# A change to a kernel

A Trainium2 kernel in raw Bass. Each change is traced through the code before it is run; then its result is given, and at the end why.

## The inputs

From the reference program:

~~~python
D_MODEL = 1024
BATCH = 1
SEQ = 256
DEPTH = 2
HEAD_DIM = 64
ATTN_Q_HEADS = D_MODEL // (2 * HEAD_DIM)
ATTN_KV_HEADS = max(1, ATTN_Q_HEADS // 4)
RET_HEADS = D_MODEL // (2 * HEAD_DIM)
ATTN_WIDTH = ATTN_Q_HEADS * HEAD_DIM
KV_WIDTH = ATTN_KV_HEADS * HEAD_DIM
RET_WIDTH = RET_HEADS * HEAD_DIM
MIX_WIDTH = ATTN_WIDTH + RET_WIDTH
IN_SPLITS = (ATTN_WIDTH,
             ATTN_WIDTH + KV_WIDTH,
             ATTN_WIDTH + 2 * KV_WIDTH,
             ATTN_WIDTH + 2 * KV_WIDTH + RET_WIDTH,
             ATTN_WIDTH + 2 * KV_WIDTH + 2 * RET_WIDTH,
             ATTN_WIDTH + 2 * KV_WIDTH + 3 * RET_WIDTH)
IN_WIDTH = ATTN_WIDTH + 2 * KV_WIDTH + 4 * RET_WIDTH
WINDOW = 128
ATTN_BLOCK = 128
RET_CHUNK = 128
ROPE_THETA = 10000.0
RET_THETA = 10000.0
D_FF = ((8 * D_MODEL // 3 + 127) // 128) * 128
LN_EPS = 1e-5
GN_EPS = 1e-6
DEEPNORM_ALPHA = (2 * DEPTH) ** 0.25
DEEPNORM_BETA = (8 * DEPTH) ** -0.25
A_HEADS = 6
A_NOPE = 64
A_ROPE = 32
A_V = 64
def setup_inputs(seed=0):
    out = dict(first_inputs(seed))
    for name, value in second_inputs(seed + 1).items():
        if name != "x":
            out[name + "_2"] = value
    return out
def setup_inputs(seed=0):
    import zlib
    import numpy as np
    out = dict(_drawn_inputs(seed))
    spreads = {}
    factors = {'attn_sinks': 8.0, 'b_ada_2': 5.918, 'q_norm_g_2': 8.0, 'kv_norm_g_2': 8.0}
    for name, (base, spread) in spreads.items():
        noise = np.random.default_rng([zlib.crc32(name.encode()), seed]).standard_normal(out[name].shape)
        drawn = base * np.exp(spread * noise) if base else spread * noise
        out[name] = __import__('jax').numpy.asarray(drawn.astype(out[name].dtype))
    for name, factor in factors.items():
        out[name] = (out[name] * factor).astype(out[name].dtype)
    return out
~~~

## The kernel

This version passes the check below. Parts that the changes do not touch are left out, as marked.

~~~python
import math
from contextlib import ExitStack
import numpy as np
import concourse.bass as bass
from concourse import mybir
F32 = mybir.dt.float32
F32R = mybir.dt.float32r
ALU = mybir.AluOpType
ACT = mybir.ActivationFunctionType
AX_X = mybir.AxisListType.X
P = 128
S = 256
TT = S // P
D = 1024
KT = D // P
HD = 64
DEPTH = 2
F = 2816
FU = 256
ROUNDS = F // FU
TAIL = 4
UNIT = KT * FU
HALF = 512
ALPHA = (2 * DEPTH) ** 0.25
LN_EPS = 1e-5
GN_EPS = 1e-6
RMS_EPS = 1e-6
NEG = -1e30
TAKEN = -3e38
TOPK = min(256, S // 4)
TOPK_PARTS = 4
A_TILE, B_TILE = 0, 1
ATTN1_HEADS, KV1_HEADS, RET_HEADS = 8, 2, 8
QA, KA, VA, QR, KR, VR, GR = 0, 512, 640, 768, 1280, 1792, 2304
IN1 = 2816
A_HEADS, A_NOPE, A_ROPE, B_HEADS, C_HEADS, IDX_HEADS = 6, 64, 32, 6, 4, 8
A_HD = A_NOPE + A_ROPE
CQ, CKV, KROPE, QB, KB, VB, QC, KC, VC, QI, KI, WI, GATE = (
    0, 768, 1024, 1056, 1440, 1824, 2208, 2464, 2720, 2976, 3488, 3552, 3560)
Q_LORA, KV_LORA = 768, 256
R_CQ, R_CKV = 0, 768
R_QA, R_VA = 0, 576
R_VB, R_KR, R_WI = 1024, 1408, 1440
R_VC = 1448
R_ROW = 1704
C_QI, C_KI, C_QKB, C_QKC = 0, 4, 5, 11
C_TILES = 15
MOD = 3 * D
MOD_CHUNKS = 16
MOD_STEPS = MOD_CHUNKS // 2
MOD_W = MOD // MOD_CHUNKS
STAGES = [("ffn", 0, 1), ("mix1", 0, 2), ("ffn", 0, 3), ("ffn", 1, 1), ("mix1", 1, 2), ("ffn", 1, 3),
          ("mix2", 0, 0), ("mix2", 1, 0)]
FIRST2, LAST = 6, 7
KIND = [k for k, _, _ in STAGES]
LAYER = [l for _, l, _ in STAGES]
STEPS = {"W": [(0, (0, 1, 2, 3)), (1, (0, 1)), (1, (2, 3))],
         "B": [(0, (0, 1, 2)), (1, (0, 1)), (1, (2,))],
         "A": [(0, (0, 1, 2)), (1, (0, 1)), (1, (2,))],
         "C": [(0, (0, 1)), (1, (0, 1))]}
RET_STEPS = [(0, 0), (0, 1), (1, 1)]
IDX_STEPS = [(0, (0, 1, 2, 3)), (1, (0, 1)), (1, (2, 3))]
GROUP_HEADS = {"W": 8, "A": 6, "B": 6, "C": 4}
GROUP_COL = {"W": 0, "A": 0, "B": 384, "C": 768}
YPARTS = {"mix1": [(0, 1, 2, 3), (4, 5, 6, 7)], "mix2": [(0, 1, 2), (3, 4, 5), (6, 7)]}
BLOCKS = {"mix1": {"KV": ([("KV", 0)], 0, 256, (4, 4), (0, 256)),
                   "QA": ([("QA", 0), ("QA", 1)], 0, 512, (5, 1), (0, 0)),
                   "QR": ([("QR", 0), ("QR", 1)], 0, 512, (0, 5), (0, 0)),
                   "KR": ([("KR", 0), ("KR", 1)], 0, 512, (4, 5), (0, 0)),
                   "VR": ([("VR", 0), ("VR", 1)], 0, 512, (4, 5), (0, 0)),
                   "GR": ([("GR", 0), ("GR", 1)], 0, 512, (4, 5), (0, 0))},
          "mix2": {"L0": ([("L0", 0), ("L0", 1)], 0, 512, (4, 0), (0, 0)),
                   "L1": ([("L1", 0), ("L1", 1)], 0, 512, (5, 1), (0, 0)),
                   "VBX": ([("VBX", 0), ("VBX", 1)], 0, 424, (5, 4), (0, 0)),
                   "UQ0": ([("UQ", 0)], 0, 288, (4, 5), (0, 0)),
                   "UQ1": ([("UQ", 1)], 0, 288, (4, 5), (0, 0)),
                   "UK": ([("UKV", 0)], 0, 384, (4, 5), (0, 0)),
                   "UV": ([("UKV", 0)], 384, 384, (4, 5), (0, 0)),
                   "VC": ([("VC", 0)], 0, 256, (4, 5), (0, 0))}}
TURNED = {("QB", 0): (4, C_QKB, 2), ("QB", 1): (5, C_QKB + 2, 2), ("QB", 2): (4, C_QKB + 4, 2),
          ("QI", 0): (5, C_QI, 2), ("QI", 1): (4, C_QI + 2, 2), ("KI", 0): (5, C_KI, 1),
          ("QC", 0): (4, C_QKC, 2), ("QC", 1): (5, C_QKC + 2, 2),
# ... lines 83 to 114 left out
FIRST_UNITS, FIRST_KS = 2, 4
def xt(s, i):
    return [("xt", s, i, h) for h in range(2)]
# ... lines 118 to 151 left out
def row(s, name, i):
    return [("row", s, name, i, h) for h in range(len(BLOCKS[KIND[s]][name][0]))]
# ... lines 154 to 191 left out
def listed(order, s):
    def part(w):
        return tuple(part(v) for v in w.split("/")) if "/" in w else int(w) if w.isdigit() else w
    jobs = []
    for w in order.split():
        to = s + (w[0] == "+")
        if to < len(KIND):
            kind, *rest = w.lstrip("+").split(":")
            jobs.append((kind, to, *(part(v) for v in rest)))
    return jobs
def mix1_jobs(s):
    return listed(MIX1_ORDER, s)
def mix2_jobs(s):
    return listed(MIX2_ORDER, s) + ([("gains", s + 1)] if s < LAST else [])
JOBS = []
# ... lines 207 to 222 left out
def columns_of(job):
    kind, s = job[:2]
    ks, width, _ = unit_shape(*unit_of(job))
    if kind == "row":
        return ks * BLOCKS[KIND[s]][job[2]][2]
    return ks * width * (2 if kind == "T" else 1)
def uses(jobs):
    units, first, last, streamed = [], {}, {}, [0]
    for j, job in enumerate(jobs):
        got = unit_of(job)
        if got is not None:
            if got not in first:
                first[got] = j
                units.append(got)
            last[got] = j
        streamed.append(streamed[-1] + (columns_of(job) if got is not None else 0))
    assert [last[u] for u in units] == sorted(last[u] for u in units), "units are given back in order"
    return units, first, last, streamed
SLOTS = 5
SPLIT_BEHIND = 5 * 1024
SBUF_FIRST, SLOTS_AT, SBUF_END = 8320, 9216, 229368
IDLE_START, IDLE_FIRST = 8, 4
def with_splits(jobs):
    units, first, last, streamed = uses(jobs)
    placed, places, at = set(jobs), [[] for _ in jobs], 0
# ... lines 248 to 261 left out
JOBS = with_splits(JOBS)
UNITS, FIRST_USE, LAST_USE, _ = uses(JOBS)
NUMBER = {u: n for n, u in enumerate(UNITS)}
for kind_ in ("hi", "lo"):
    assert [q[1:] for q in JOBS if q[0] == kind_] == [(*u, h) for u in UNITS[FIRST_UNITS:] for h in range(2)], "split in order"
SLOT = [n % SLOTS for n in range(len(UNITS))]
AFTER = [n - SLOTS if n >= SLOTS else None for n in range(len(UNITS))]
LANDINGS = []
for n_, u_ in enumerate(UNITS):
    before = [LANDINGS[m] for m in range(n_) if SLOT[m] == SLOT[n_]]
    LANDINGS.append((before[-1] if before else 0) + (16 * len(unit_shape(*u_)[2]) if n_ >= FIRST_UNITS else 0))
def gu_bank(s, r, i):
    return 4 + (r if s > 0 and r < 2 else i)
class Counts:
    def __init__(self):
        self.total, self.value = {}, {}
    def add(self, name, key, n=1):
        self.total[name] = self.total.get(name, 0) + n
        self.value[name, key] = self.total[name]
    def so_far(self, name):
        return self.total.get(name, 0)
COUNT = Counts()
TURN = {}
BANK_BEFORE = {}
SCORES_BEFORE = {}
STEP_BEFORE = {}
BUFFER, BUFFER_BEFORE = {}, {}
READ_BEFORE = {}
ENDS = {}
def turn_banks_of(job):
    kind, s = job[:2]
    return {"xt": ((job[-1] + (job[2] if s == 0 else 0)) % 2 if kind == "xt" else 0,), "ht": (0,), "spread": (1,), "tr": (0, 1), "turn": (0, 1),
            "trret": (job[-1] % 2,) if kind == "trret" else (), "trlat": (job[-1] % 2,) if kind == "trlat" else (),
            "trA": (job[-1] % 2,) if kind == "trA" else (),
            "ycols": ((job[2] + job[3]) % 2,) if kind == "ycols" and KIND[s] == "mix1" and job[3] == 1 else ()}.get(kind, ())
# ... lines 297 to 299 left out
    for j, job in enumerate(JOBS):
# ... lines 301 to 413 left out
at = COUNT.value
# ... lines 415 to 425 left out
        at = T1_DECAY + (h % 2 * 4 + h // 2) * 256
        tab1[:, at:at + 256] = np.where(col >= row, np.exp((col - row) * log_gamma[h]), 0.0) * HD ** -0.5
    pos = np.arange(S, dtype=np.float64)[:, None]
    def rotation(freqs):
        ang = (pos.astype(np.float32) * freqs.astype(np.float32)[None, :]).astype(np.float64)
        both = np.concatenate([np.cos(ang), np.sin(ang)], axis=1)
        return both.reshape(TT, P, -1).transpose(1, 0, 2).reshape(P, -1)
# ... lines 433 to 439 left out
        at = T2_B + (h % 2 * 3 + h // 2) * 256
        tab2[:, at:at + 256] = np.where(times > 0, log_times - slopes[h] * back, NEG)
    for h in range(C_HEADS):
        at = T2_C + (h % 2 * 2 + h // 2) * 256
        tab2[:, at:at + 256] = np.where(back >= 0, -slopes[B_HEADS + h] * back, NEG)
    tab2[:, T2_ROPE:T2] = rotation(10000.0 ** (-np.arange(0, A_ROPE, 2) / A_ROPE))
    return tab1.astype(np.float32), tab2.astype(np.float32), np.eye(P, dtype=np.float32)
def head_of(group, pair, half):
    return pair + 4 * half if group == "W" else 2 * pair + half
class Steps:
    def __init__(self, eng, sem, marks):
        self.eng, self.sem, self.marks, self.n = eng, sem, marks, 0
    def wait(self, instruction):
        instruction.then_inc(self.sem, 1)
        self.n += 1
        self.eng.wait_ge(self.sem, self.n)
    def settle(self):
        self.eng.sem_inc(self.marks, 1)
def build(nc, t, out):
    with ExitStack() as ctx:
        place = [SBUF_FIRST]
        def sb(name, shape, dt=F32, offset=None):
            size = 4 * math.prod(shape[1:])
            if offset is None:
                offset = place[0]
                place[0] += size
                assert place[0] <= SBUF_END, (name, place[0])
            return nc.alloc_sbuf_tensor_at(name, shape, dt, offset=offset), offset
        def sem(name):
            return ctx.enter_context(nc.semaphore(name))
# ... lines 470 to 476 left out
        y, _ = sb("y", [P, TT, D])
        col_hi, _ = sb("col_hi", [P, KT, S], F32R)
        col_lo, _ = sb("col_lo", [P, KT, S], F32R)
        lat_hi, lat_at = sb("lat_hi", [P, KT, S], F32R)
        lat_lo, _ = sb("lat_lo", [P, KT, S], F32R)
        arena, _ = sb("arena", [P, 10880])
        att, _ = sb("att", [P, 3, 2, HALF])
        table, _ = sb("table", [P, max(T1, T2)])
        ident, _ = sb("ident", [P, P])
        ones, _ = sb("ones", [P, P])
        norm_g, _ = sb("norm_g", [P, D])
        norm_b, _ = sb("norm_b", [P, D])
        mod, _ = sb("mod", [P, MOD])
        small, _ = sb("small", [P, 62])
        prob_t = att[:, 2, :, :]
        h_rows = att[:, 0:2, :, :].rearrange("p t a b -> p t (a b)")
        silu_rows = arena[:, 0:512].rearrange("p (a n) -> p a n", a=2)
        hidden = arena[:, 512:1536].rearrange("p (r t n) -> p r t n", r=2, t=TT)
        rows1 = arena[:, 0:TT * IN1].rearrange("p (t n) -> p t n", t=TT)
        o = TT * IN1
        q1_t = arena[:, o:o + 1024].rearrange("p (j s) -> p j s", j=4)
        k1_t = arena[:, o + 1024:o + 1280]
        qr_t = arena[:, o + 1280:o + 2304].rearrange("p (j s) -> p j s", j=4)
        kr_t = arena[:, o + 2304:o + 3328].rearrange("p (j s) -> p j s", j=4)
        rot_tmp = arena[:, o + 3328:o + 3840]
        square = arena[:, o + 3840:o + 4352]
        decayed = mod[:, :].rearrange("p (q f j s) -> p q f j s", q=3, f=2, j=4)
        rows2 = arena[:, 0:TT * R_ROW].rearrange("p (t n) -> p t n", t=TT)
        o = TT * R_ROW + KT * S
        cols2 = arena[:, o:o + C_TILES * S].rearrange("p (j s) -> p j s", j=C_TILES)
        ka = arena[:, o:o + TT * A_HEADS * A_HD].rearrange("p (t h d) -> p t h d", t=TT, h=A_HEADS)
        o += C_TILES * S
        idx_score = arena[:, o:o + 512].rearrange("p (t s) -> p t s", t=TT)
        not_taken = arena[:, o + 512:o + 1024].rearrange("p (t s) -> p t s", t=TT)
        rope_tmp = arena[:, o + 1024:o + 1536]
        gate_t = arena[:, TT * R_ROW:TT * R_ROW + KT * S].rearrange("p (k s) -> p k s", k=KT)
        lat_f, _ = sb("lat_rows", [P, 2, KT * S], F32, lat_at)
        qa_t = lat_f[:, 0, 0:A_HEADS * S].rearrange("p (h s) -> p h s", h=A_HEADS)
        ka_t = lat_f[:, 1, 0:A_HEADS * S].rearrange("p (h s) -> p h s", h=A_HEADS)
        lat_spare = lat_f[:, :, A_HEADS * S:KT * S]
        ada_w = mod[:, 0:KT * MOD_W].rearrange("p (k n) -> p k n", k=KT)
        ada_sum = mod[:, KT * MOD_W:(KT + 1) * MOD_W]
        ada_row = mod[0:1, (KT + 1) * MOD_W:(KT + 2) * MOD_W]
        ada_bias = mod[0:1, (KT + 2) * MOD_W:(KT + 3) * MOD_W]
        mod_rows = nc.dram_tensor("mod_rows", (DEPTH, MOD), F32, kind="Internal").ap()
        gain_gate = mod[:, 2 * D:3 * D]
        def shift_scale(s):
            return table[:, 0:2 * D] if s == FIRST2 else mod[:, 0:2 * D]
        room = [[few_first, 0], [small, 0]]
        def few(n):
            place_ = next(v for v in room if v[1] + n <= v[0].shape[1])
            place_[1] += n
            return place_[0][:, place_[1] - n:place_[1]]
        stats = few(TT * 12).rearrange("p (t a b) -> p t a b", t=TT, a=2)
        gn_sum = few(TT * 8).rearrange("p (t h) -> p t h", t=TT)
        gn_var = few(TT * 8).rearrange("p (t h) -> p t h", t=TT)
        gn_rstd = few(TT * 8).rearrange("p (t h) -> p t h", t=TT)
        lat_var = few(TT * 2).rearrange("p (t a) -> p t a", t=TT)
        lat_rstd = few(TT * 2).rearrange("p (t a) -> p t a", t=TT)
        row_max = few(TT * 8).rearrange("p (t h) -> p t h", t=TT)
        neg_max = {g: few(TT * 8).rearrange("p (t h) -> p t h", t=TT) for g in "ABC"}
        row_sum = {g: few(TT * 8).rearrange("p (t h) -> p t h", t=TT) for g in "ABC"}
        neg_max["W"], row_sum["W"] = neg_max["A"], row_sum["A"]
        row_inv = few(TT * 8).rearrange("p (t h) -> p t h", t=TT)
        sink_e = few(TT * 8).rearrange("p (t h) -> p t h", t=TT)
        sinks = few(8)
        top8 = few(8)
        idx_w = few(TT * 8).rearrange("p (t h) -> p t h", t=TT)
        c_raw = few(KT)
        c_silu = few(KT)
        minus_half = few(8)
        mean_var = few(TT * 2).rearrange("p (t a) -> p t a", t=TT)
        rstd = few(TT)
        ps = ctx.enter_context(nc.psum_tensor("ps", [P, 8, HALF], F32))
        landed = [sem(f"w_landed{j}") for j in range(SLOTS)]
        hi_ready, lo_ready, used = sem("w_hi_ready"), sem("w_lo_ready"), sem("w_used")
        turned, free = [sem("turned0"), sem("turned1")], [sem("free0"), sem("free1")]
        (group_done, silu_done, hidden_done, copied, hi_part, scores, score_free, maxed, probs, mixed, read_out,
         weighed, y_cols, ret_mixed, half_sum, var_ready, rstd_ready, h_ready, x_ready, y_ready, rope_done, rotated, idx_w_ready,
         idx_summed, rope_a_done, rope_k_done, squares, latent, folded, mod_summed, mod_row) = (
            sem(n) for n in ("group_done", "silu_done", "hidden_done", "copied", "hi_part", "scores", "score_free", "maxed",
                             "probs", "mixed", "read_out", "weighed", "y_cols", "ret_mixed", "half_sum", "var_ready", "rstd_ready",
# ... lines 559 to 564 left out
        params_in, sinks_in, gains_in, mod_in, gate_in, chunk_in, bias_in, mod_stored = (
            sem(n) for n in ("norm_params_landed", "sinks_landed", "latent_gains_landed", "shift_scale_landed",
                             "gate_landed", "ada_chunk_landed", "ada_bias_landed", "mod_stored"))
# ... lines 568 to 571 left out
        def half_of(tile, n, h):
            ks, width, _ = unit_shape(*UNITS[n])
            whole = tile[:, 0:ks * width].rearrange("p (k n) -> p k n", k=ks)
            if UNITS[n][1][0] in ("down", "out"):
                return whole[:, :, h * HALF:(h + 1) * HALF]
            return whole[:, h * ks // 2:(h + 1) * ks // 2, :]
        def bank(b, n=HALF):
            return ps[:, b, 0:n]
        def by_pair(tile, t_, group, pairs):
            if group == "W":
                v = tile[:, t_, :].rearrange("p (f j) -> p f j", f=2)
            else:
                v = tile[:, t_, :].rearrange("p (j f) -> p f j", f=2)
            return v[:, :, pairs[0]:pairs[-1] + 1]
        def sink_of(pairs):
            return sinks.rearrange("p (f j) -> p f j", f=2)[:, :, pairs[0]:pairs[-1] + 1]
        def sum_banks(s, i):
            return {("ffn", 0): 0, ("ffn", 1): 2}.get((KIND[s], i), (4, 0)[i])
        block = ctx.enter_context(nc.Block())
        @block.sync
        def _(sp):
            def x_load(i, h):
                cols = slice(h * HALF, (h + 1) * HALF)
                sp.dma_start(x[:, i, cols], t["x"][0, i * P:(i + 1) * P, cols]).then_inc(x_in[i][h], 16)
            def first_load(p):
                n, k = divmod(p, FIRST_KS)
                dst = raw[n][:, k * HALF:(k + 1) * HALF].rearrange("p (a f) -> p a f", a=2)
                row = n * HALF + k * P
                src = t["ffn1_w_gu"][0, row:row + P, :].rearrange("p (a f) -> p a f", a=2)[:, :, 0:FU]
                sp.dma_start(dst, src).then_inc(first_in[p], 16)
# ... lines 602 to 630 left out
            for i in range(TT):
                for hf in range(2):
                    cols = slice(hf * HALF, (hf + 1) * HALF)
                    sp.wait_ge(x_ready, at["x_ready", (LAST + 1, i, hf)])
                    sp.sem_inc(s_marks, 1)
                    sp.dma_start(out[0, i * P:(i + 1) * P, cols], x[:, i, cols]).then_inc(out_landed, 16)
            sp.wait_ge(out_landed, 2 * 16 * TT)
        @block.tensor
        def _(pe):
            in_tile = set()
            def three(dst, a_hi, a_lo, b_hi, b_lo, start, stop):
                pe.matmul(dst, a_hi, b_hi, start=start, stop=False)
                pe.matmul(dst, a_hi, b_lo, start=False, stop=False)
                return pe.matmul(dst, a_lo, b_hi, start=False, stop=stop)
            def keep_warm(times, b):
                for _ in range(times):
                    pe.matmul(bank(b, P), ones[:, :], ones[:, :], start=True, stop=True)
            def parts_of(n):
                ks, width, _ = unit_shape(*UNITS[n])
                return [w[SLOT[n]][:, 0:ks * width].rearrange("p (k n) -> p k n", k=ks) for w in (w_hi, w_lo)]
            def unit_ready(n, j, h):
                if FIRST_USE[UNITS[n]] == j and n >= FIRST_UNITS:
                    pe.wait_ge(lo_ready, 2 * (n - FIRST_UNITS) + h + 1)
            def tile_ready(s, i, hf):
                if (s, i, hf) not in in_tile:
                    in_tile.add((s, i, hf))
                    b, n = TURN["xt", s, i, hf][0]
                    pe.wait_ge(free[b], n + 1)
            def bank_ready(group):
                if BANK_BEFORE[group] is not None:
                    name, value = BANK_BEFORE[group]
                    pe.wait_ge({"hidden": hidden_done, "copied": copied}[name], value)
            def signal_end(last, n, j, group):
                if LAST_USE[UNITS[n]] == j:
                    last.then_inc(used, 1)
                elif group in ENDS:
                    last.then_inc(group_done, 1)
            def rows_by(n, j, group, i, dst, a_hi, a_lo, kts, cols, start, stop):
                hi, lo = parts_of(n)
                tok = slice(i * P, (i + 1) * P)
# ... lines 671 to 695 left out
            def turn(job, which, tiles):
                b, n = TURN[job][which]
                if n > 0:
                    pe.wait_ge(free[b], n)
                for src, c in tiles:
                    width = math.prod(src.shape[1:])
                    last = pe.transpose(ps[0:width, 6 + b, c:c + P], src, ident[:, :])
                last.then_inc(turned[b], 1)
            def turns_done(job):
                for b, n in TURN[job]:
                    pe.wait_ge(free[b], n + 1)
            def scores_free(job):
                if SCORES_BEFORE[job]:
                    pe.wait_ge(score_free, SCORES_BEFORE[job])
# ... lines 710 to 712 left out
            for j, job in enumerate(JOBS):
                kind, s = job[:2]
                got = unit_of(job)
                if got is not None:
                    n = NUMBER[got]
                    unit_ready(n, j, 0)
                if kind == "xt":
                    i, hf = job[2:]
                    src = h_rows if KIND[s] == "mix2" else x
                    if s == 0:
                        pe.wait_ge(x_in[i][hf], 16)
                    elif KIND[s] == "mix2":
                        pe.wait_ge(h_ready, at["h_ready", (s, i, hf)])
                    else:
                        pe.wait_ge(x_ready, at["x_ready", (s, i, hf)])
                    turn(job, 0, [(src[:, i, (4 * hf + k) * P:(4 * hf + k + 1) * P], k * P) for k in range(4)])
                elif kind == "gu":
                    r, i, h = job[2:]
                    if h == 0:
                        bank_ready((s, r, i))
                    b = gu_bank(s, r, i)
                    rows_by(n, j, (s, r, i), i, bank(b), col_hi, col_lo, range(4 * h, 4 * h + 4), slice(0, 512), h == 0, h == 1)
                elif kind == "ht":
                    r = job[2]
                    pe.wait_ge(hidden_done, at["hidden", (s, r, 1)])
                    turn(job, 0, [(hidden[:, r % 2, i, f * P:(f + 1) * P], f * S + i * P) for f in range(2) for i in range(TT)])
                elif kind == "spread":
                    b, m = TURN[job][0]
                    pe.wait_ge(mod_summed, at["modsum", ("modsum", s, job[2])])
                    pe.wait_ge(free[b], m)
                    pe.matmul(bank(7, MOD_W), ones[:, :], ada_sum, start=True, stop=True).then_inc(turned[b], 1)
                elif kind == "down":
                    r, i = job[2:]
                    turns_done(("ht", s, r))
                    q = 2 * (r % 4)
                    wide(n, j, s, ("down", r), i, lat_hi, lat_lo, (q, q + 1), r == 0, r == ROUNDS - 1)
                elif kind == "T":
                    name = got[1]
                    b, _, tiles = TURNED[name]
                    bank_ready((s, name, None))
                    hi, lo = parts_of(n)
                    for c in range(tiles):
                        for k in range(KT):
                            if c == 0 and k == KT // 2:
                                unit_ready(n, j, 1)
                            last = three(ps[:, b, c * S:(c + 1) * S], hi[:, k, c * P:(c + 1) * P], lo[:, k, c * P:(c + 1) * P],
                                         col_hi[:, k, :], col_lo[:, k, :], k == 0, k == KT - 1)
                    last.then_inc(used, 1)
                elif kind == "row":
                    name, i, h = job[2:]
                    units, c0, width, banks, places = BLOCKS[KIND[s]][name]
                    if h == 0:
                        bank_ready((s, name, i))
                    if name == "UQ0":
                        for hf in range(2):
                            turns_done(("trlat", s, i, hf))
                    ks = unit_shape(*got)[0]
                    src, first = {"UQ": (("lat"), 0), "UK": ("lat", 6), "UV": ("lat", 6)}.get(name[:2], ("col", ks * h))
                    a_hi, a_lo = (lat_hi, lat_lo) if src == "lat" else (col_hi, col_lo)
                    rows_by(n, j, (s, name, i), i, ps[:, banks[i], places[i]:places[i] + width], a_hi, a_lo,
                            range(first, first + ks), slice(c0, c0 + width), h == 0, h == len(units) - 1)
                elif kind == "tr":
# ... lines 775 to 917 left out
                    def ready(h):
                        if o_ == 0 and i == 0:
                            bank_ready((s, "out", 0, h))
                        if o_ == 0 and i == 1 and h == 0:
                            pe.wait_ge(score_free, SCORES_BEFORE[job])
                    wide(n, j, s, ("out", o_), i, lat_hi, lat_lo, (2 * o_, 2 * o_ + 1), o_ == 0, o_ == 3, ready)
        @block.scalar
        def _(act):
            def split(n, h):
                j = SLOT[n]
                if h == 0:
                    act.wait_ge(landed[j], LANDINGS[n])
                act.activation(half_of(w_hi[j], n, h), half_of(raw[j], n, h), ACT.Copy).then_inc(hi_ready, 1)
            def turn_wait(job, which=0):
                b, n = TURN[job][which]
                act.wait_ge(turned[b], n + 1)
                return b
            def turn_copy(job, dst, src_n, which=0, rows=P):
                b = turn_wait(job, which)
                act.activation(dst, ps[0:rows, 6 + b, 0:src_n], ACT.Copy).then_inc(free[b], 1)
            def group_end(group):
                name, value = ENDS[group]
                act.wait_ge(ends[name], value)
            def first_split(p):
                n, k = divmod(p, FIRST_KS)
                act.wait_ge(first_in[p], 16)
                piece = slice(k * HALF, (k + 1) * HALF)
                act.activation(w_hi[n][:, piece], raw[n][:, piece], ACT.Copy).then_inc(first_hi, 1)
            for j, job in enumerate(JOBS):
# ... lines 947 to 951 left out
                elif kind == "xt":
                    i, hf = job[2:]
                    b = turn_wait(job)
                    act.activation(col_hi[:, 4 * hf:4 * hf + 4, i * P:(i + 1) * P],
                                   bank(6 + b).rearrange("p (k s) -> p k s", k=4), ACT.Copy).then_inc(hi_part, 1)
                    if (s, i, hf) == (0, 1, 1):
                        act.wait_ge(c_in, 16)
# ... lines 959 to 972 left out
                elif kind == "T":
# ... lines 974 to 977 left out
                    act.activation(dst[:, first:first + tiles, :],
                                   bank(b, tiles * S).rearrange("p (t n) -> p t n", t=tiles), func).then_inc(copied, 1)
                elif kind == "row" and job[4] == len(BLOCKS[KIND[s]][job[2]][0]) - 1:
                    name, i, _ = job[2:]
# ... lines 982 to 1004 left out
                elif kind == "idx":
# ... lines 1006 to 1010 left out
                    else:
                        for b, n in TURN[("turn",) + before[1:]]:
                            act.wait_ge(turned[b], n + 1)
                    prob = att[:, BUFFER[job], :, :]
                    n = len(pairs) * (i + 1) * P
                    for half in range(2):
                        act.wait_ge(scores, SCORES_BEFORE[job] + half + 1)
                        act.activation(prob[:, half, 0:n], bank(half, n), ACT.Relu).then_inc(score_free, 1)
                elif kind == "score":
                    group, m = job[2:]
# ... lines 1021 to 1050 left out
                elif kind == "trlat":
                    i, hf = job[2:]
                    b = turn_wait(job)
                    act.activation(lat_hi[:, 4 * hf:4 * hf + 4, i * P:(i + 1) * P],
                                   bank(6 + b).rearrange("p (k s) -> p k s", k=4), ACT.Copy).then_inc(hi_part, 1)
                elif kind == "trA":
                    g = job[2]
# ... lines 1058 to 1061 left out
                elif kind == "attn":
                    i = job[2]
                    act.wait_ge(mixed, at["mixed", (s, "W", 2 * i)])
                    act.activation(y[:, i, 0:HALF], bank(2 + i), ACT.Copy).then_inc(read_out, 1)
                elif kind == "mix" and job[2] != "W" and job[3] in (0, len(STEPS[job[2]]) - 1):
                    group, m = job[2:]
                    i, c, n = STEPS[group][m][0], GROUP_COL[group], GROUP_HEADS[group] * HD
                    act.wait_ge(x_ready, at["x_ready", (s, i, 1)])
                    act.wait_ge(mixed, at["mixed", job[1:]])
                    act.activation(y[:, i, c:c + n], bank(2 + i, n), ACT.Copy).then_inc(read_out, 1)
                elif kind == "ycols":
                    i, part = job[2:]
                    tiles = YPARTS[KIND[s]][part]
                    if TURN[job]:
                        src = bank(6 + turn_wait(job), len(tiles) * P)
                    else:
                        src = y[:, i, tiles[0] * P:(tiles[-1] + 1) * P]
# ... lines 1079 to 1085 left out
        def _(dve):
            steps = Steps(dve, v_steps, v_marks)
            tt, stt, ts = dve.tensor_tensor, dve.scalar_tensor_tensor, dve.tensor_scalar
            def split(n, h):
                j = SLOT[n]
                dve.wait_ge(hi_ready, 2 * (n - FIRST_UNITS) + h + 1)
                tt(half_of(w_lo[j], n, h), half_of(raw[j], n, h), half_of(w_hi[j], n, h).bitcast(F32), ALU.subtract)\
                    .then_inc(lo_ready, 1)
            def first_split(p):
                n, k = divmod(p, FIRST_KS)
                dve.wait_ge(first_hi, p + 1)
                piece = slice(k * HALF, (k + 1) * HALF)
                tt(w_lo[n][:, piece], raw[n][:, piece], w_hi[n][:, piece].bitcast(F32), ALU.subtract).then_inc(first_lo, 1)
            def lo_part(key, src, hi, lo, b):
                dve.wait_ge(hi_part, at["hi_part", key])
                tt(lo, src, hi.bitcast(F32), ALU.subtract).then_inc(free[b], 1)
            def norm(s, i):
                name, value = ENDS["sums", s, i]
                b = sum_banks(s, i)
                halves = [slice(h * HALF, (h + 1) * HALF) for h in range(2)]
                for h, cols in enumerate(halves):
# ... lines 1107 to 1111 left out
                    if KIND[s] == "mix2":
                        if i == 0 and h == 0:
                            dve.wait_ge(gate_in, at["gateload", ("gateload", s)])
                        steps.wait(stt(y[:, i, cols], gain_gate[:, cols], 1.0, total, ALU.add, ALU.mult))
                        total = y[:, i, cols]
                    steps.wait(stt(y[:, i, cols], x[:, i, cols], ALPHA, total, ALU.mult, ALU.add))
                    last = dve.bn_stats(stats[:, i, h, :], y[:, i, cols])
                    if h == 1:
                        steps.wait(last)
                steps.settle()
                steps.wait(dve.bn_aggr(mean_var[:, i, :], stats[:, i, :, :]))
                ts(mean_var[:, i, 1:2], mean_var[:, i, 1:2], LN_EPS, None, ALU.add).then_inc(var_ready, 1)
                mu = mean_var[:, i, 0:1]
# ... lines 1125 to 1130 left out
                for cols in halves:
# ... lines 1132 to 1134 left out
                    else:
                        last = stt(y[:, i, cols], y[:, i, cols], mu, norm_g[:, cols], ALU.subtract, ALU.mult)
                steps.wait(last)
                dve.wait_ge(rstd_ready, at["rstd", ("norm", s, i)])
                for cols in halves:
# ... lines 1140 to 1142 left out
                    else:
                        stt(x[:, i, cols], y[:, i, cols], rstd[:, i:i + 1], norm_b[:, cols], ALU.mult, ALU.add)\
                            .then_inc(x_ready, 1)
            def rope(x1, x2, whole, sin, shape, cos_whole, tmp1, tmp2):
                tt(tmp1, x2, sin.to_broadcast(shape), ALU.mult)
                steps.wait(tt(tmp2, x1, sin.to_broadcast(shape), ALU.mult))
                steps.wait(tt(whole, whole, cos_whole, ALU.mult))
                tt(x1, x1, tmp1, ALU.subtract)
                return tt(x2, x2, tmp2, ALU.add)
            dve.memset(minus_half, -0.5).then_inc(const_ready, 1)
            dve.memset(ones[:, :], 1.0).then_inc(const_ready, 1)
            for j, job in enumerate(JOBS):
                kind, s = job[:2]
                if kind == "first":
                    first_split(job[2])
                elif kind == "lo":
                    split(NUMBER[job[1:3]], job[3])
                elif kind == "xt":
                    i, hf = job[2:]
                    tiles, toks = slice(4 * hf, 4 * hf + 4), slice(i * P, (i + 1) * P)
                    b = TURN[job][0][0]
                    lo_part(job, bank(6 + b).rearrange("p (k s) -> p k s", k=4), col_hi[:, tiles, toks],
                            col_lo[:, tiles, toks], b)
                elif kind == "gu" and job[4] == 1:
                    r, i, _ = job[2:]
                    nth = at["silu", (s, r, i)]
                    if r >= 2:
                        b, n = TURN["ht", s, r - 2][0]
                        dve.wait_ge(turned[b], n + 1)
                    dve.wait_ge(silu_done, nth)
                    stt(hidden[:, r % 2, i, :], silu_rows[:, nth % 2, :], 0.5, ps[:, gu_bank(s, r, i), FU:2 * FU],
                        ALU.mult, ALU.mult).then_inc(hidden_done, 1)
                elif kind == "ht":
                    q = 2 * (job[2] % 4)
                    b = TURN[job][0][0]
                    lo_part(job, bank(6 + b), lat_hi[:, q:q + 2, :].rearrange("p a b -> p (a b)"),
                            lat_lo[:, q:q + 2, :].rearrange("p a b -> p (a b)"), b)
                elif kind == "modsum":
                    if at["modsum", job] == 1:
                        dve.wait_ge(c_ready, 1)
                    dve.wait_ge(chunk_in, at["chunk_in", job])
                    steps.wait(ts(ada_sum, ada_w[:, 0, :], c_silu[:, 0:1], None, ALU.mult))
                    for k in range(1, KT):
                        last = stt(ada_sum, ada_w[:, k, :], c_silu[:, k:k + 1], ada_sum, ALU.mult, ALU.add)
                        if k < KT - 1:
                            steps.wait(last)
                    last.then_inc(mod_summed, 1)
                elif kind == "modrow":
                    b, n = TURN["spread", s, job[2]][0]
                    dve.wait_ge(bias_in, at["bias_in", ("modsum", s, job[2])])
                    dve.wait_ge(turned[b], n + 1)
                    tt(ada_row, ps[0:1, 7, 0:MOD_W], ada_bias, ALU.add).then_inc(mod_row, 1)
                    dve.wait_ge(mod_row, at["modrow", job])
                    dve.sem_inc(free[b], 1)
                elif kind == "norm":
                    norm(s, job[2])
                elif kind == "xlate":
                    i = job[2]
                    if i == 0:
                        dve.wait_ge(params_in, at["params_in", s - 1])
                    steps.wait(stt(y[:, i, :], y[:, i, :], mean_var[:, i, 0:1], norm_g[:, :], ALU.subtract, ALU.mult))
                    stt(x[:, i, :], y[:, i, :], rstd[:, i:i + 1], norm_b[:, :], ALU.mult, ALU.add).then_inc(x_ready, 1)
                elif kind == "rope":
                    i = job[2]
                    if s == 1 and i == 0:
                        dve.wait_ge(tables_in, 16)
                    dve.wait_ge(copied, max(at["copied", (s, "KV", i)], at["copied", (s, "QA", i)]))
                    heads = ATTN1_HEADS + KV1_HEADS
                    v = rows1[:, i, QA:VA].rearrange("p (h f d) -> p h f d", h=heads, f=2)
                    cos, sin = (table[:, T1_ROPE + 64 * i + c:T1_ROPE + 64 * i + c + 32] for c in (0, 32))
                    tmp = att[:, 2, :, 0:320].rearrange("p f (h d) -> p f h d", h=heads)
                    if i > 0:
                        dve.wait_ge(rope_done, at["rope", ("rope", s, i - 1)])
                    rope(v[:, :, 0, :], v[:, :, 1, :], v, sin.unsqueeze(1), [P, heads, 32],
                         cos.unsqueeze(1).unsqueeze(1).to_broadcast([P, heads, 2, 32]), tmp[:, 0, :, :], tmp[:, 1, :, :])\
                        .then_inc(rope_done, 1)
                elif kind == "rot":
                    what, i = job[2:]
                    dve.wait_ge(copied, at["copied", (s, what + "R", i)])
                    first = QR if what == "Q" else KR
                    v = rows1[:, i, first:first + 512].rearrange("p (h d f) -> p h d f", h=RET_HEADS, f=2)
                    cos, sin = (table[:, T1_RET + 64 * i + c:T1_RET + 64 * i + c + 32] for c in (0, 32))
# ... lines 1225 to 1230 left out
                elif kind == "fold":
# ... lines 1232 to 1237 left out
                    if s > FIRST2:
                        dve.wait_ge(copied, at["copied", (s - 1, "UV", 1)])
                    steps.wait(stt(spare, halves(scale2), 1.0, halves(norm_b[:, :]), ALU.add, ALU.mult))
                    tt(halves(shift2), halves(shift2), spare, ALU.add).then_inc(folded, 1)
                    stt(scale2, scale2, 1.0, norm_g[:, :], ALU.add, ALU.mult).then_inc(folded, 1)
                elif kind == "score":
# ... lines 1244 to 1251 left out
                    if before is not None and before[0] == "score":
                        for b, nth in TURN[("turn",) + before[1:]]:
                            dve.wait_ge(turned[b], nth + 1)
                    score = att[:, BUFFER[job], :, :]
                    scale = A_HD ** -0.5 if group == "A" else HD ** -0.5
# ... lines 1257 to 1271 left out
                    if group == "C":
                        steps.wait(last)
                    else:
                        dve.wait_ge(score_free, SCORES_BEFORE[job] + 2)
                    top = by_pair(row_max, i, group, pairs)
                    steps.wait(dve.tensor_reduce(top, score[:, :, 0:n * keys].rearrange("p f (j s) -> p f j s", j=n),
                                                 AX_X, ALU.max))
                    if group == "W":
                        steps.wait(tt(top, top, sink_of(pairs), ALU.max))
                    negative = by_pair(neg_max[group], i, group, pairs)
                    last = ts(negative, top, -1.0, None, ALU.mult)
                    if group == "W":
                        steps.wait(last)
                        last = tt(by_pair(sink_e, i, group, pairs), negative, sink_of(pairs), ALU.add)
                    last.then_inc(maxed, 1)
                elif kind == "weigh":
# ... lines 1288 to 1292 left out
                    if group == "W":
                        steps.wait(tt(total, total, by_pair(sink_e, i, group, pairs), ALU.add))
                    steps.wait(dve.reciprocal(inverse, total))
                    prob = att[:, BUFFER["score", s, group, m], :, 0:n * keys].rearrange("p f (j s) -> p f j s", j=n)
                    tt(prob, prob, inverse.unsqueeze(3).to_broadcast([P, 2, n, keys]), ALU.mult).then_inc(weighed, 1)
                elif kind == "ret":
                    q = job[2]
# ... lines 1300 to 1304 left out
                elif kind == "gn":
# ... lines 1306 to 1309 left out
                    dve.wait_ge(ret_mixed, at["ret_mixed", ("retmix", s, i)])
                    steps.wait(dve.tensor_reduce(gn_sum[:, i, :], o_, AX_X, ALU.add))
                    steps.wait(ts(gn_sum[:, i, :], gn_sum[:, i, :], 1.0 / HD, None, ALU.mult))
                    steps.wait(tt(yr, o_, spread(gn_sum[:, i, :]), ALU.subtract))
                    steps.wait(tt(sq, yr, yr, ALU.mult))
                    steps.wait(dve.tensor_reduce(gn_var[:, i, :], sq, AX_X, ALU.add))
                    ts(gn_var[:, i, :], gn_var[:, i, :], 1.0 / HD, GN_EPS, ALU.mult, ALU.add).then_inc(var_ready, 1)
                elif kind == "gnx":
                    i = job[2]
                    yr = y[:, i, HALF:D].rearrange("p (h d) -> p h d", h=8)
                    dve.wait_ge(rstd_ready, at["rstd", ("gn", s, i)])
                    steps.wait(tt(yr, yr, gn_rstd[:, i, :].unsqueeze(2).to_broadcast([P, 8, HD]), ALU.mult))
                    dve.wait_ge(copied, at["copied", (s, "GR", i)])
                    tt(y[:, i, HALF:D], y[:, i, HALF:D], rows1[:, i, GR:IN1], ALU.mult).then_inc(y_ready, 1)
                elif kind == "latent":
                    i = job[2]
# ... lines 1326 to 1346 left out
                elif kind == "idx":
# ... lines 1348 to 1353 left out
                    for half in range(2):
                        dve.wait_ge(score_free, SCORES_BEFORE[job] + half + 1)
                        prob = att[:, BUFFER[job], :, :]
                        for q, pair in enumerate(pairs):
# ... lines 1358 to 1360 left out
                            if (half, pair) != (1, pairs[-1]):
                                steps.wait(last)
                    last.then_inc(idx_summed, 1)
                elif kind == "topk":
# ... lines 1365 to 1369 left out
                    for _ in range(TOPK // 8 // TOPK_PARTS):
                        steps.settle()
                        steps.wait(dve.max(top8, cur))
                        steps.settle()
                        steps.wait(dve.match_replace(cur, top8, cur, TAKEN))
                    if part == TOPK_PARTS - 1:
                        steps.wait(ts(not_taken[:, i, 0:keys], cur, TAKEN / 2, NEG, ALU.is_gt, ALU.mult))
                elif kind == "ropeA":
                    i = job[2]
# ... lines 1379 to 1388 left out
                elif kind == "ropeK":
# ... lines 1390 to 1393 left out
                    tmp = rope_tmp[:, 256 + 32 * i:288 + 32 * i]
                    steps.wait(rope(k[:, 0, :], k[:, 1, :], k, sin, [P, 16], cos.unsqueeze(1).to_broadcast([P, 2, 16]),
                                    tmp[:, 0:16], tmp[:, 16:32]))
                    dve.tensor_copy(ka[:, i, :, A_NOPE:A_HD], rows2[:, i, R_KR:R_KR + A_ROPE].unsqueeze(1)
                                    .to_broadcast([P, A_HEADS, A_ROPE])).then_inc(rope_k_done, 1)
                elif kind == "gate":
# ... lines 1400 to 1403 left out
                    dve.wait_ge(copied, max(at["copied", (s, ("G", k // 2), None)] for k in tiles))
                    tt(v, v, gate_t[:, tiles[0]:tiles[-1] + 1, i * P:(i + 1) * P], ALU.mult).then_inc(y_ready, 1)
                elif kind == "ycols":
                    i, part = job[2:]
# ... lines 1408 to 1418 left out
        def _(pool):
            steps = Steps(pool, g_steps, g_marks)
            def chunk(s, c):
                l, first = LAYER[s], 0 if STAGES[s][2] == 1 else MOD_STEPS
                cols = slice((c + first) * MOD_W, (c + first + 1) * MOD_W)
                return l, cols
            def chunk_load(s, c):
                l, cols = chunk(s, c)
                steps.settle()
                pool.dma_start(ada_w, t["w_ada_2"][l, :, cols].rearrange("(k p) n -> p k n", p=P)).then_inc(chunk_in, 16)
            def bias_load(s, c):
                l, cols = chunk(s, c)
                pool.dma_start(ada_bias, t["b_ada_2"][l, cols].partition_broadcast(1)).then_inc(bias_in, 16)
            pool.wait_ge(const_ready, 2)
            pool.dma_start(c_raw, t["c_2"][0].rearrange("(k p) -> p k", p=P), allow_slow_non_contiguous=True).then_inc(c_in, 16)
            for j, job in enumerate(JOBS):
                kind, s = job[:2]
                if kind == "params":
                    if s > 0:
                        pool.wait_ge(x_ready, at["x_ready", (s, 1, 1)])
                    else:
                        pool.wait_ge(lo_ready, 8)
                    steps.settle()
                    l = LAYER[s]
                    g, b = (t["ln_g_2"], t["ln_b_2"]) if KIND[s] == "mix2" else (t[f"ln{STAGES[s][2]}_g"], t[f"ln{STAGES[s][2]}_b"])
                    pool.dma_start(norm_g[:, :], g[l].partition_broadcast(P)).then_inc(params_in, 16)
                    pool.dma_start(norm_b[:, :], b[l].partition_broadcast(P)).then_inc(params_in, 16)
                    if KIND[s] == "mix1":
                        pool.dma_start(sinks, t["attn_sinks"][l].partition_broadcast(P)).then_inc(sinks_in, 16)
                    if KIND[s] == "ffn":
                        chunk_load(s, 0)
                        bias_load(s, 0)
                    if s == 0:
                        pool.dma_start(table[:, 0:T1], t["table1"]).then_inc(tables_in, 16)
                elif kind == "table2" and s == FIRST2:
                    pool.wait_ge(h_ready, at["h_ready", (s, 1, 1)])
                    steps.settle()
                    pool.dma_start(table[:, 0:T2], t["table2"]).then_inc(tables_in, 16)
                elif kind == "modrow":
                    c = job[2]
                    l, cols = chunk(s, c)
                    if c + 1 < MOD_STEPS:
                        pool.wait_ge(mod_summed, at["modsum", ("modsum", s, c)])
                        chunk_load(s, c + 1)
                    pool.wait_ge(mod_row, at["modrow", job])
                    steps.settle()
                    pool.dma_start(mod_rows[l, cols].partition_broadcast(1), ada_row).then_inc(mod_stored, 16)
                    pool.wait_ge(mod_stored, at["mod_stored", job])
                    steps.settle()
                    if c + 1 < MOD_STEPS:
                        bias_load(s, c + 1)
                elif kind == "norm":
                    i = job[2]
                    pool.wait_ge(var_ready, at["var", job])
                    pool.tensor_tensor(rstd[:, i:i + 1], mean_var[:, i, 1:2], minus_half[:, 0:1], ALU.pow).then_inc(rstd_ready, 1)
                elif kind == "gn":
                    i = job[2]
                    pool.wait_ge(var_ready, at["var", job])
                    pool.tensor_tensor(gn_rstd[:, i, :], gn_var[:, i, :], minus_half, ALU.pow).then_inc(rstd_ready, 1)
                elif kind == "latent":
                    i = job[2]
                    pool.wait_ge(var_ready, at["var", job])
                    pool.tensor_tensor(lat_rstd[:, i, :], lat_var[:, i, :], minus_half[:, 0:2], ALU.pow).then_inc(rstd_ready, 1)
                elif kind == "modload":
                    if s > FIRST2:
                        pool.wait_ge(h_ready, at["h_ready", (s - 1, 1, 1)])
                    steps.settle()
                    pool.dma_start(shift_scale(s), mod_rows[LAYER[s], 0:2 * D].partition_broadcast(P)).then_inc(mod_in, 16)
                elif kind == "gains":
                    steps.settle()
                    pool.dma_start(gain_gate[:, 0:Q_LORA], t["q_norm_g_2"][LAYER[s]].partition_broadcast(P)).then_inc(gains_in, 16)
                    pool.dma_start(gain_gate[:, Q_LORA:D], t["kv_norm_g_2"][LAYER[s]].partition_broadcast(P)).then_inc(gains_in, 16)
                elif kind == "gateload":
                    pool.wait_ge(latent, at["latent", ("latent", s, 1)])
                    steps.settle()
                    pool.dma_start(gain_gate, mod_rows[LAYER[s], 2 * D:MOD].partition_broadcast(P)).then_inc(gate_in, 16)
def kernel(**inputs):
    import concourse.bacc as bacc
    from concourse.bass_utils import run_bass_kernel_spmd
    nc = bacc.Bacc("TRN2", target_bir_lowering=False, num_devices=1, dynamic_dma_scratch_size=8192)
    arrays = {f"in_{k}": np.ascontiguousarray(v) for k, v in inputs.items()}
    for name, table in zip(("table1", "table2", "ident"), shape_tables()):
        arrays[f"in_{name}"] = table
    t = {k[3:]: nc.dram_tensor(k, v.shape, mybir.dt.from_np(v.dtype), kind="ExternalInput").ap()
         for k, v in arrays.items()}
    out = nc.dram_tensor("out_0", (1, S, D), F32, kind="ExternalOutput").ap()
# ... lines 1505 to 1508 left out
~~~

## The check

Each version is built for the chip and then run in the instruction-level simulator with its race detector on. The run must end, and the outputs must be finite and agree with the reference within bounds. A version can fail by a data race, a semaphore race, a deadlock, NaN or inf, wrong values, a read of memory that it has not written, or a refusal by the build. The simulator fills memory that was never written with NaN and refuses most reads of bytes that still belong to an earlier tile.

## Change 1, to the kernel above

~~~diff
--- before.py
+++ after.py
@@ -49,6 +49,7 @@
 MOD_CHUNKS = 16
 MOD_STEPS = MOD_CHUNKS // 2
 MOD_W = MOD // MOD_CHUNKS
+MOD_Q = MOD_W // 4
 STAGES = [("ffn", 0, 1), ("mix1", 0, 2), ("ffn", 0, 3), ("ffn", 1, 1), ("mix1", 1, 2), ("ffn", 1, 3),
           ("mix2", 0, 0), ("mix2", 1, 0)]
 FIRST2, LAST = 6, 7
@@ -516,7 +517,7 @@
         lat_spare = lat_f[:, :, A_HEADS * S:KT * S]
         ada_w = mod[:, 0:KT * MOD_W].rearrange("p (k n) -> p k n", k=KT)
         ada_sum = mod[:, KT * MOD_W:(KT + 1) * MOD_W]
-        ada_row = mod[0:1, (KT + 1) * MOD_W:(KT + 2) * MOD_W]
+        ada_rows = mod[:, (KT + 1) * MOD_W:(KT + 1) * MOD_W + MOD_Q]
         ada_bias = mod[0:1, (KT + 2) * MOD_W:(KT + 3) * MOD_W]
         mod_rows = nc.dram_tensor("mod_rows", (DEPTH, MOD), F32, kind="Internal").ap()
         gain_gate = mod[:, 2 * D:3 * D]
@@ -740,7 +741,10 @@
                     b, m = TURN[job][0]
                     pe.wait_ge(mod_summed, at["modsum", ("modsum", s, job[2])])
                     pe.wait_ge(free[b], m)
-                    pe.matmul(bank(7, MOD_W), ones[:, :], ada_sum, start=True, stop=True).then_inc(turned[b], 1)
+                    for g in range(4):
+                        last = pe.matmul(ps[32 * g:32 * g + 32, 7, 0:MOD_Q], ones[:, 0:32], ada_sum[:, g * MOD_Q:(g + 1) * MOD_Q],
+                                         start=True, stop=True)
+                    last.then_inc(turned[b], 1)
                 elif kind == "down":
                     r, i = job[2:]
                     turns_done(("ht", s, r))
@@ -1181,7 +1185,9 @@
                     if at["modsum", job] == 1:
                         dve.wait_ge(c_ready, 1)
                     dve.wait_ge(chunk_in, at["chunk_in", job])
+                    dve.wait_ge(bias_in, at["bias_in", job])
                     steps.wait(ts(ada_sum, ada_w[:, 0, :], c_silu[:, 0:1], None, ALU.mult))
+                    steps.wait(tt(ada_sum[0:1, :], ada_sum[0:1, :], ada_bias, ALU.add))
                     for k in range(1, KT):
                         last = stt(ada_sum, ada_w[:, k, :], c_silu[:, k:k + 1], ada_sum, ALU.mult, ALU.add)
                         if k < KT - 1:
@@ -1189,9 +1195,10 @@
                     last.then_inc(mod_summed, 1)
                 elif kind == "modrow":
                     b, n = TURN["spread", s, job[2]][0]
-                    dve.wait_ge(bias_in, at["bias_in", ("modsum", s, job[2])])
                     dve.wait_ge(turned[b], n + 1)
-                    tt(ada_row, ps[0:1, 7, 0:MOD_W], ada_bias, ALU.add).then_inc(mod_row, 1)
+                    if at["mod_stored", job] > 16:
+                        dve.wait_ge(mod_stored, at["mod_stored", job] - 16)
+                    dve.tensor_copy(ada_rows, ps[:, 7, 0:MOD_Q]).then_inc(mod_row, 1)
                     dve.wait_ge(mod_row, at["modrow", job])
                     dve.sem_inc(free[b], 1)
                 elif kind == "norm":
@@ -1460,13 +1467,12 @@
                     if c + 1 < MOD_STEPS:
                         pool.wait_ge(mod_summed, at["modsum", ("modsum", s, c)])
                         chunk_load(s, c + 1)
+                        bias_load(s, c + 1)
                     pool.wait_ge(mod_row, at["modrow", job])
                     steps.settle()
-                    pool.dma_start(mod_rows[l, cols].partition_broadcast(1), ada_row).then_inc(mod_stored, 16)
+                    pool.dma_start(mod_rows[l, cols].rearrange("(g n) -> g n", g=4), ada_rows[0:P:32, :]).then_inc(mod_stored, 16)
                     pool.wait_ge(mod_stored, at["mod_stored", job])
                     steps.settle()
-                    if c + 1 < MOD_STEPS:
-                        bias_load(s, c + 1)
                 elif kind == "norm":
                     i = job[2]
                     pool.wait_ge(var_ready, at["var", job])
~~~

### Trace

1. The diff, in order.
   - `MOD_Q = MOD_W // 4`: MOD is 3072, MOD_W is 192, so MOD_Q is 48.
   - `ada_row` (partition 0, columns 1728 to 1919 of `mod`) becomes `ada_rows` (128 partitions, columns 1728 to 1775).
   - PE `spread`: one matmul into bank 7 becomes four, into partitions 32g to 32g+31, columns 0 to 47.
   - DVE `modsum`: a new wait on `bias_in`, and an add of `ada_bias` into partition 0 of `ada_sum`.
   - DVE `modrow`: the `bias_in` wait goes, a `mod_stored` wait arrives, and `tt` becomes `tensor_copy`.
   - Pool `modrow`: `bias_load(s, c + 1)` moves up beside `chunk_load`, and the store takes four partitions.

2. Layout. `ada_w` covers columns 0 to 1535, `ada_sum` 1536 to 1727, `ada_rows` 1728 to 1775 and `ada_bias` 1920 to 2111 on partition 0. Nothing overlaps. The footprint does grow to partitions 1 to 127. Could those bytes be live in an ffn stage? The other users of the columns are `decayed` in mix1 and `shift_scale` from `modload`. `ada_sum`, also 128 partitions wide, is written by DVE earlier in every round, after the `params` load that waits on `x_ready`. DVE writes `ada_rows` later still. No new live range is entered there.

3. The matmuls. `pe.matmul(ps[32 * g:32 * g + 32, 7, 0:MOD_Q], ones[:, 0:32], ada_sum[:, g * MOD_Q:(g + 1) * MOD_Q], ...)`: K is 128, M is 32, N is 48. For g = 0 the columns are 0 to 47, for g = 1 they are 48 to 95, and for g = 3 they are 144 to 191, which ends at 192. The output starts are partitions 0, 32, 64 and 96. The Trainium skill's TensorE page gives 0/32/64/96 as the allowed column tile starts. Each has `start=True` in one bank; does a later one clear an earlier result? The skill's PSUM page limits the clear to the quadrants written, and it clears bits rather than data. Each group is one matmul, so nothing accumulates afterwards.

4. Completion of the four. Only the last carries `.then_inc(turned[b], 1)`. The skill's TensorE page states that MATMULs complete in program order, so the increment covers all four. The count stays at one per `spread`, so the `TURN` numbers remain valid. Before them, `pe.wait_ge(free[b], m)` orders all four after the previous reader of bank 7, because PE takes them in order behind that wait.

5. The `modsum` arithmetic. `ts` writes `ada_sum` and is waited. The new `tt` adds the bias on partition 0 and is waited by `steps.wait`. Then k = 1 reads the updated sum, and so on to k = 7, whose `last` increments `mod_summed`. The ones matmul sums 128 partitions, and the bias sits in exactly one, so it enters once. Element g*48+n of the chunk ends in every partition of quadrant g, column n. Both inputs of the new `tt` start at partition 0 in SBUF, and shapes are [1, 192] throughout.

6. Arrival of the bias. For c = 0, `params` issues `chunk_load(s, 0)` and `bias_load(s, 0)`. For c = 1, Pool job `modrow` 0 waits for `mod_summed` of modsum 0 and then issues both loads. DVE waits at `at["bias_in", job]` with job `("modsum", s, c)`, the same key the removed line built. Could bias_load c+1 overwrite a bias being read? Its only reader is now the `tt` in modsum c, completed before the k = 7 operation that raises `mod_summed`. Pool waits for that value. Two loads never share `bias_in` in flight, since modsum c has already waited for load c. In c = 7 neither load is issued.

7. Does the earlier `bias_in` wait close a cycle? Modsum c+1 needs load c+1, which needs only modsum c and Pool reaching `modrow` c. `chunk_in` for c+1 was already issued at that same point under the same condition. No new edge arises, whichever way modsum c+1 and modrow c are placed.

8. The removed block carried a hidden order: bias_load c+1 used to follow the completed store c, and DVE waited on that bias before rewriting `ada_row`. Is a rewrite of `ada_rows` during a store now possible? The new lines are `if at["mod_stored", job] > 16: dve.wait_ge(mod_stored, at["mod_stored", job] - 16)`. Round 1 of stage 0 has value 16 and no wait, with no prior store. Round 2 waits for 16, and round 8 (value 128) waits for 112. The first round of the next ffn stage has value 144 and waits for 128. Store k+1 is issued only after `mod_row` k+1, which follows this wait on DVE, so 16k can be met only by full completion of the first k. The DMA partial-count hazard is absent.

9. Cycle test for that wait: store c-1 depends on `mod_row` c-1 and Pool's earlier jobs, all ahead of modrow c in list order. It can complete.

10. Reading PSUM. `dve.tensor_copy(ada_rows, ps[:, 7, 0:MOD_Q])` reads 128 partitions by 48 columns, all written by the four matmuls. It is an fp32 PSUM to SBUF copy, legal for VectorE. `free[b]` is still incremented after `dve.wait_ge(mod_row, ...)`, so bank 7 is released only after the read completes.

11. The store. `ada_rows[0:P:32, :]` picks partitions 0, 32, 64 and 96, shape [4, 48]; the DRAM side is 192 elements as [4, 48]. Is a partition step of 32 legal? The one-row rule for dim 0 concerns compute engines. The skill's DMA page has the partition taken from dim 0 and faults only later dims that step partitions; here the step is in dim 0. Runs are 192 contiguous bytes. Source row g holds chunk elements 48g to 48g+47, matching "(g n)". The Trainium skill does not say more on stepped leading dims.

12. Users after the stage. `decayed` in mix1 overwrites these columns; its waits are in the left-out `ret` lines. The old store also read a span inside the same 128-partition `decayed` region (column 1728 onward), and the new store finishes under the same `mod_stored` total. `gains` overwrites part of `ada_bias` from column 2048; the last bias read is now earlier, and Pool passed `mod_row` 7 after it. `modload` reads DRAM after Pool waited for each store.

13. Neighbours on Pool. `bias_load` directly after `chunk_load` is the pair already in `params`. The store keeps its wait on `mod_row` and its settle, so each instruction has its ordering.

14. Weighing. No fault was found. The riskiest new access is the DVE rewrite of `ada_rows` while a store may still read it, closed by `dve.wait_ge(mod_stored, at["mod_stored", job] - 16)`. Residual doubt lies in the builder accepting the stepped partition slice and the output at partition 96. The forecast is a pass.

Verdict before the run: it passes the check (chance of passing: 84 in 100).

### Result

The version passed the check. It also gave the right result on a Trainium2 chip.

## Why change 1 passed

A near version failed with a data race:

~~~text
RaceCondition: Single-core race (core 0)
WRITE(mod_78) without proper synchronization with prior op READ(mod_78) that updates mod_stored to 16, but this WRITE only waited on mod_stored >= 0. The prior op is SDMA packets on SWDGE queue 0 (qPoolDynamic) engines 0,1,2,3 (#8 on engine 0).
Prior Instruction I-14041 :  PL DMACopy out=[dt.float32@mod_rows_set:[[48, 4], [1, 48]]] in=[dt.float32@mod_78_set+1728:[[98304, 4], [1, 48]]] queue=qPoolDynamic mode=Copy oob_is_err=True cce_op=AluOpType.bypass single_packet=False ant_dge_precooked=False  update:S[mod_stored]+=16
[cut]
~~~

From that version to this one:

~~~diff
--- before.py
+++ after.py
@@ -1197,4 +1197,6 @@
                     b, n = TURN["spread", s, job[2]][0]
                     dve.wait_ge(turned[b], n + 1)
+                    if at["mod_stored", job] > 16:
+                        dve.wait_ge(mod_stored, at["mod_stored", job] - 16)
                     dve.tensor_copy(ada_rows, ps[:, 7, 0:MOD_Q]).then_inc(mod_row, 1)
                     dve.wait_ge(mod_row, at["modrow", job])
~~~

The easiest place to break is the rewrite of `ada_rows` on DVE while the previous chunk's store still reads it. Before the change, `bias_load(s, c + 1)` ran on Pool only after `pool.wait_ge(mod_stored, ...)` for chunk c, and DVE's `bias_in` wait in `modrow` passed that order on. The change moves the load ahead of the store, so a `bias_in` wait no longer says anything about the store. `dve.wait_ge(mod_stored, at["mod_stored", job] - 16)` supplies the order directly: the second round waits for 16, the eighth for 112. Store c is issued only after `mod_row` for c, which DVE raises behind that wait, so no later store can help fill the count.

The near version differs only by lacking these two lines. Its message names the store as the READ, with source `mod_78_set+1728` and step 98304. Column 1728 is the start of `ada_rows`, and 98304 is 32 rows of 3072. The WRITE had `only waited on mod_stored >= 0` where 16 was needed; that WRITE is likely the next `dve.tensor_copy(ada_rows, ...)`, which the message does not name. The rule comes from the message and the code, and the DMA skill page agrees: only the full increment shows that the DMA is done.

The trace in hindsight. The forecast was right. Step 8 decided it: it found the order lost with the moved `bias_load` and closed it with the new `mod_stored` wait. Its values 16, 112 and 128 recount correctly.

Step 2 is false in one detail: "after the `params` load that waits on `x_ready`" does not hold in stage 0, where Pool runs `pool.wait_ge(lo_ready, 8)`. The conclusion does not depend on it.

Step 12 rested on left-out `ret` lines for `decayed`. Step 9 took the job order within a round from lines not printed. The result settles the doubts of step 14: the build accepted `ada_rows[0:P:32, :]` and the matmul output at partition 96, and the chip gave right values.

To carry over. When a DMA load moves ahead of a store's completion wait, check whether another engine's wait on that load was also what kept it from rewriting the store's source. If so, look for a direct wait on the store's full count before the rewrite.
